# A change to a kernel

A Trainium2 kernel in Tile. Each change is traced through the code before it is run; then its result is given, and at the end why.

## The inputs

From the reference program:

~~~python
D_MODEL = 1024
BATCH = 1
SEQ = 1024
DEPTH = 1
N_META = 16
D_MIX = D_MODEL
EPS = 1e-6
DIFF_HEADS = 4
DIFF_QK_DIM = 64
DIFF_V_DIM = 2 * DIFF_QK_DIM
DIFF_WIDTH = DIFF_HEADS * DIFF_V_DIM
ATTN_BLOCK = 128
REL_BUCKETS = 32
REL_MAX_DIST = 128
HGRN_HEADS = 4
HGRN_EXPAND = 128
HGRN_WIDTH = D_MIX - DIFF_WIDTH
HGRN_HEAD_V = HGRN_WIDTH // HGRN_HEADS
HGRN_KDIM = HGRN_HEADS * HGRN_EXPAND
HGRN_CHUNK = 16
COL_SIZES = [DIFF_HEADS * 2 * DIFF_QK_DIM,
             DIFF_HEADS * 2 * DIFF_QK_DIM,
             DIFF_WIDTH,
             HGRN_KDIM,
             HGRN_KDIM,
             HGRN_WIDTH,
             HGRN_WIDTH]
IN_COLS = sum(COL_SIZES)
SPLITS = [int(s) for s in np.cumsum(COL_SIZES)[:-1]]
D_FF = 2816
CONV_WIDTH = 3
kernel_name = "hymba_diffattn_hgrn2_convffn_layer"
_drawn_inputs = setup_inputs
def setup_inputs(seed: int = 0) -> dict:
    key = jax.random.key(seed)
    ks = jax.random.split(key, 17)
    f32 = jnp.float32
    def nrm(k, shape, s):
        return jax.random.normal(k, shape, f32) * s
    def gain(k, shape):
        return 1.0 + 0.02 * jax.random.normal(k, shape, f32)
    return {
        "x": nrm(ks[0], (BATCH, SEQ, D_MODEL), 1.0),
        "meta_tokens": nrm(ks[1], (N_META, D_MODEL), 1.0),
        "rel_bias_table": nrm(ks[2], (REL_BUCKETS, DIFF_HEADS), 0.5),
        "hgrn_lb_logits": nrm(ks[3], (DEPTH + 1, HGRN_KDIM), 0.1),
        "ln_mix_pre": gain(ks[4], (DEPTH, D_MODEL)),
        "ln_mix_post": gain(ks[5], (DEPTH, D_MODEL)),
        "w_in": nrm(ks[6], (DEPTH, D_MODEL, IN_COLS), D_MODEL ** -0.5),
        "diff_lambda": nrm(ks[7], (DEPTH, 4, DIFF_QK_DIM), 0.1),
        "diff_subln": gain(ks[8], (DEPTH, DIFF_V_DIM)),
        "hgrn_gnorm": gain(ks[9], (DEPTH, HGRN_HEAD_V)),
        "w_out": nrm(ks[10], (DEPTH, D_MIX, D_MODEL), D_MIX ** -0.5),
        "ln_ffn_pre": gain(ks[11], (DEPTH, D_MODEL)),
        "ln_ffn_post": gain(ks[12], (DEPTH, D_MODEL)),
        "w_ffn_up": nrm(ks[13], (DEPTH, D_MODEL, 2 * D_FF), D_MODEL ** -0.5),
        "ffn_conv_w": nrm(ks[14], (DEPTH, CONV_WIDTH, 2 * D_FF), CONV_WIDTH ** -0.5),
        "ffn_conv_b": nrm(ks[15], (DEPTH, 2 * D_FF), 0.01),
        "w_ffn_down": nrm(ks[16], (DEPTH, D_FF, D_MODEL), D_FF ** -0.5),
    }
def setup_inputs(seed=0):
    import zlib
    import numpy as np
    out = dict(_drawn_inputs(seed))
    spreads = {}
    factors = {'ln_mix_post': 3.299,
     'diff_subln': 4.154,
     'hgrn_gnorm': 5.17,
     'ln_ffn_pre': 3.39,
     'ln_ffn_post': 4.999,
     'ffn_conv_b': 6.939}
    for name, (base, spread) in spreads.items():
        noise = np.random.default_rng([zlib.crc32(name.encode()), seed]).standard_normal(out[name].shape)
        drawn = base * np.exp(spread * noise) if base else spread * noise
        out[name] = __import__('jax').numpy.asarray(drawn.astype(out[name].dtype))
    for name, factor in factors.items():
        out[name] = (out[name] * factor).astype(out[name].dtype)
    return out
~~~

## The kernel

This version passes the check below. Parts that the changes do not touch are left out, as marked.

~~~python
import math
from contextlib import ExitStack, nullcontext
import concourse.bass as bass
import concourse.tile as tile
from concourse import mybir
from concourse._compat import with_exitstack
from concourse.masks import make_identity
F32 = mybir.dt.float32
F32R = mybir.dt.float32r
U8 = mybir.dt.uint8
AF = mybir.ActivationFunctionType
ALU = mybir.AluOpType
AX = mybir.AxisListType
PSUM = bass.MemoryType.PSUM
P = 128
META = 16
SEQ = 1024
L = META + SEQ
D = 1024
KD = D // P
DFF = 2816
NF = DFF // P
HEADS = 4
NBLK = 9
# ... lines 25 to 42 stand in the diff
    def __getattr__(self, name):
        call = getattr(self.engine, name)
        def issue(*args, **kw):
            ins = call(*args, **kw)
            return self.tc.keep_in_program_order(ins) if self.state["ordered"] else ins
        return issue
def interleave(dense, sides, fill, lead=0):
    sides = list(sides)
    live = True
    def feed(budget):
        nonlocal live
        while live and budget > 0:
            c = next(dense, False)
            if c is False:
                live = False
            elif c is None:
                return
            else:
                budget -= c
    feed(lead)
    while sides:
        for s in list(sides):
            c = next(s, False)
            if c is False:
                sides.remove(s)
                continue
            feed(fill * (c or 1))
    feed(1e12)
@with_exitstack
def layer_kernel(ctx: ExitStack, tc: tile.TileContext, x, meta, xt, relative, lbl, gpre, gpost, win,
# ... lines 73 to 75 left out
    V, A = Ordered(tc, nc.vector, state), Ordered(tc, nc.scalar, state)
    G = Ordered(tc, nc.gpsimd, state)
    T, SY = nc.tensor, nc.sync
    def pool(name, bufs, side="left", space=None):
        kw = {"side": side} if space is None else {"space": space}
# ... lines 81 to 85 left out
    A.preload_act_table_set("natural_log_exp_and_others")
    ctx.enter_context(tc.manual_schedule(engines={mybir.EngineType.PE}))
    c_cm, cp = pool("const", 1)
# ... lines 89 to 95 stand in the diff
    make_identity(nc, ident)
    eps = const([P, 1], "eps")
    G.memset(eps, EPS)
    one = const([P, 1], "one")
    G.memset(one, 1.0)
    lb = const([P, HEADS], "lb")
    omlb = const([P, HEADS], "omlb")
    nomlb = const([P, HEADS], "nomlb")
# ... lines 104 to 109 left out
    G.memset(m0.bitcast(F32), 0.0)
    m0_7 = const([P, 2, 1, 2], "m0_7", F32R)
    hsc = dp.tile([SEQ, D], F32, tag="hsc", name="hsc")
    gsc = dp.tile([DFF, SEQ], F32, tag="gsc", name="gsc")
    tsc = dp.tile([4, DFF // 2, 512], F32, tag="tsc", name="tsc")
# ... lines 115 to 123 stand in the diff
        A.copy(hi, raw)
        with nullcontext() if after is None else tc.issue_after(after.ins):
            low = (eng or G).tensor_tensor(lo, raw, hi.bitcast(F32), op=ALU.subtract)
        if eng in (None, G):
            lows.append(low)
        return low
    def load_split(src, name, where=None, bufs=4):
        raw = wp.tile([P, 512], F32, tag="wr", name=f"wr_{name}", bufs=WR)
        hi = (where or wp).tile([P, 512], F32R, tag="wh", name=f"wh_{name}", bufs=bufs)
        lo = (where or wp).tile([P, 512], F32R, tag="wl", name=f"wl_{name}", bufs=bufs)
        last_load.append(SY.dma_start(raw, src))
        split(hi, lo, raw)
        return hi, lo
    def rstd_of(dst, ss, n):
        A.activation(dst, ss, AF.Ln, bias=eps[: dst.shape[0]], scale=1.0 / n)
        return A.activation(dst, dst, AF.Exp, scale=-0.5)
    mx_cm, mxp = pool("mix", 1)
    MIX = {"X0": 2064, "X1": 2176, "X2": 2080}
    def mix_tile(tag, dt, name):
        return mxp.tile([P, MIX[tag]], dt, tag=tag, name=name)
    def gap(where, name, n):
        where.tile([P, n // 4], F32, tag=name, name=name, bufs=1)
    def long_tile(name):
        return mix_tile("X0", F32, name)
    def parts_tile(name):
        return mxp.tile([P, 2, 384], F32R, tag="ms", name=f"ms{name}", bufs=2)
    def parts_store(k, b0, b1, m, off):
        n = b1 - b0
        for l in range(2):
# ... lines 153 to 160 stand in the diff
            kk = k + NF // 2 * r
            return wdown[P * kk: P * (kk + 1), 512 * c: 512 * (c + 1)]
        def add(j, k, src):
            with tc.issue_after(lows[-1].ins):
                G.dma_start(tsc[j][P * k: P * (k + 1)], src, accum_op=ALU.add, max_dma_last_dim=512)
        def copies(k):
            for j, r, c in ((0, 0, 1), (2, 1, 1), (1, 1, 1), (3, 1, 0)):
                with tc.issue_after(last_load[-1].ins):
# ... lines 169 to 172 left out
        stages = ((0, copies), (1, firsts), (2, lambda k: add(1, k, tsc[0][P * k: P * (k + 1)])),
                  (3, lambda k: add(3, k, tsc[1][P * k: P * (k + 1)])))
# ... lines 175 to 177 left out
                if rest == 0 and 0 <= k < NF // 2:
                    do(k)
            yield
# ... lines 181 to 208 stand in the diff
    xr = []
# ... lines 210 to 231 stand in the diff
            r = rows(i)
            if i in on_vector:
                V.tensor_tensor(x_rows[i][:r], x_rows[i][:r], x_rows[i][:r], op=ALU.mult)
                V.reduce_sum(ss[:r, c:c + 1], x_rows[i][:r], axis=AX.X)
            else:
                A.activation(x_rows[i][:r], x_rows[i][:r], AF.Square, accum_out=ss[:r, c:c + 1])
        rstd_of(ss, ss, D)
        res = {}
        for c, i in enumerate(blks):
            r = rows(i)
            res[i] = zp.tile([P, P], F32, tag="dg", name=f"dg{i}", bufs=3)
            if i in (1, 2, 3, 6):
                A.mul(res[i], ident, ss[:, c:c + 1])
            else:
                V.tensor_scalar(res[i][:r, :r], ident[:r, :r], ss[:r, c:c + 1], None, ALU.mult)
        return res
    def x_spread(g, stats):
        pt = ps_m(f"prs{g}")
        o = 0
        for i in range(*GROUPS[g]):
            r = rows(i)
            T.matmul(pt[:, o:o + r], ones[:r], stats[i][:r, :r], start=True, stop=True)
            o += r
        return pt[:, :o]
# ... lines 256 to 264 stand in the diff
        SY.dma_start(sub8, subln)
        V.tensor_scalar(sub8, sub8, 0.8, None, ALU.mult)
        SY.dma_start(gn, gnorm)
        SY.dma_start(cwt, cw)
        SY.dma_start(cbt, cb)
        lmx = zp.tile([P, HEADS], F32, tag="lmx", name="lmx", bufs=1)
# ... lines 271 to 300 left out
        pt = ps_m(f"pb{h}")
# ... lines 302 to 307 left out
    def to_nat(dst, srcT, b0, b1, name):
        pt = ps_m(f"pn_{name}")
        j0 = max(b0, 1)
        off = start(j0) - start(b0)
# ... lines 312 to 319 left out
    def sigmoid(dst, e, src):
        A.activation(e, src, AF.Exp, scale=-1.0)
        V.tensor_scalar(e, e, BIG, None, ALU.min)
        A.activation(e, e, AF.Ln, bias=one)
        A.activation(dst, e, AF.Exp, scale=-1.0)
    late = []
    carry = []
    halved = [None]
    ends = {}
    def carried():
# ... lines 330 to 341 stand in the diff
        def ev_f(g, b0, b1, t0, t1, pt):
            fs = t["f"][:, t0:t1]
            sigmoid(fs, t["kr"][:, t0:t1], pt)
            A.activation(t["kr"][:, t0:t1], fs, AF.Identity, bias=omlb[:, h:h + 1], scale=nomlb[:, h:h + 1])
            A.activation(fs, fs, AF.Identity, bias=lb[:, h:h + 1], scale=omlb[:, h:h + 1])
        def ev_q(g, b0, b1, t0, t1, pt):
            A.mul(t["q"][:, t0:t1], pt, 128 ** -0.5)
        def ev_i(g, b0, b1, t0, t1, pt):
            ht = hp.tile([P, 384], F32, tag="ht", name=f"ht{h}_{g}", bufs=3)
            A.copy(ht[:, : t1 - t0], pt)
            late.append((t["vn"], ht, b0, b1, f"vh{h}_{g}"))
# ... lines 353 to 362 stand in the diff
    def hgrn_head(t, done=None):
        h, f, kr, vn = t["h"], t["f"], t["kr"], t["vn"]
        big = range(1, NBLK)
# ... lines 366 to 372 stand in the diff
            pr = src.rearrange("p (b two) -> p b two", two=2)
            halved[0] = G.tensor_tensor(dst, pr[:, :, 0], pr[:, :, 1], op=ALU.mult)
        halve(f, t1)
        halve(t1, t2)
        def diag():
            pt = ps_m(f"pd{h}")
# ... lines 379 to 387 left out
        def level(lev):
# ... lines 389 to 415 left out
            if lev == 2:
                off = 0
                for src, w in ((t2, 130), (None, 65), (None, 32), (None, 16), (None, 8)):
                    src = tree[-1] if w != 32 else tree[-1][:, 1:]
# ... lines 420 to 435 left out
            else:
                for g in range(4):
                    gs = slice(32 * g, 32 * g + 32)
                    ends["a"] = A.copy(am[gs, :8, gs], a32[gs])
        diag()
        yield 3
        for lev in range(1, 8):
            level(lev)
# ... lines 444 to 450 stand in the diff
            pt = ps_m(f"pk{nm}")
            nn = 3 if b1 < NBLK else 2
            for c in range(nn):
                T.transpose(pt[:, c * P:(c + 1) * P], kr[:, start(b0 + c):start(b0 + c) + P], ident)
            A.copy(kn[:, :nn], pt[:, : nn * P].rearrange("p (n c) -> p n c", c=P))
            yield
            pu = ps_m(f"pu{nm}")
# ... lines 458 to 474 left out
            on, ss = norm_tiles(nm)
            for c in range(3):
                A.activation(on[:, c], po[:, c * P:(c + 1) * P], AF.Square, accum_out=ss[:, c:c + 1])
            t0, t9 = start(b0), start(b1 - 1) + P
            tail = normed(4 + h, b0, po[:, : 3 * P].rearrange("p (n c) -> p n c", n=3), on, ss, P, 3, gn, nm, q(t0, t9), t["gate"][:, t0:t9])
            next(tail)
            yield
            if b1 == NBLK and done is None:
                carry.append(tail)
                return
# ... lines 485 to 490 stand in the diff
                if 0 <= step - g:
                    next(chains[g], None)
            yield 2.5
# ... lines 494 to 496 left out
    def norm_tiles(nm):
        return (hp.tile([P, 3, P], F32, tag="on", name=f"on{nm}", bufs=2),
                hp.tile([P, 8], F32, tag="nss", name=f"nss{nm}", bufs=2))
    def normed(k, b0, src, on, ss, C, n, gain, nm, raw=None, gate=None):
# ... lines 501 to 508 left out
        pt = ps_m(f"ss{nm}")
        W = start(b0 + n - 1) + rows(b0 + n - 1) - start(b0)
# ... lines 511 to 513 left out
        if gate is None:
            raw = on.rearrange("p n c -> p (n c)")[:, :W]
# ... lines 516 to 521 left out
        if b0 == 0:
            hl = [m0_7[:, l, 0] if k == KD - 1 else m0[:, 32 * l + 2 * k:32 * l + 2 * k + 2] for l in range(2)]
            halves(hl[0], hl[1], slice(META - 2, META))
        first = max(b0, 1)
# ... lines 526 to 535 left out
    def attn_in(h):
        qs = [ap_.tile([P, L], F32R, tag=f"q{m}", name=f"q{m}_{h}") for m in range(2)]
        ks = [ap_.tile([P, L], F32R, tag=f"k{m}", name=f"k{m}_{h}") for m in range(2)]
        vn = ap_.tile([P, NBLK, P], F32, tag="avn", name=f"avn{h}")
        G.memset(vn[:, 0], 0.0)
        rr = ap_.tile([P, 256], F32, tag="rr", name=f"rr{h}")
        own = [slice(0, 64), slice(64, 128)]
        oth = [slice(64, 128), slice(0, 64)]
        def ev_q(g, b0, b1, t0, t1, pt):
            for m in range(2):
                A.mul(qs[m][own[m], t0:t1], pt[own[m]], 0.125)
            for m in range(2):
                V.scalar_tensor_tensor(qs[m][oth[m], t0:t1], pt[own[m]], 0.125, qs[m][own[m], t0:t1].bitcast(F32), ALU.mult, ALU.subtract)
        def ev_k(g, b0, b1, t0, t1, pt):
            for m in range(2):
                A.copy(ks[m][own[m], t0:t1], pt[own[m]])
            for m in range(2):
                V.tensor_tensor(kl[m][own[m], t0:t1], pt[own[m]], ks[m][own[m], t0:t1].bitcast(F32), op=ALU.subtract)
            for m in range(2):
                A.copy(ks[m][oth[m], t0:t1], ks[m][own[m], t0:t1].bitcast(F32))
        def ev_v(g, b0, b1, t0, t1, pt):
# ... lines 557 to 563 stand in the diff
        pend = {}
        def scores(i):
            r = rows(i)
            q0 = start(i)
            W = q0 + r
            nm = f"{h}_{i}"
            pb = ap_.tile([P, 2, L], F32, tag="pb", name=f"pb{nm}", bufs=2)
# ... lines 571 to 617 left out
        def values(i):
            r = rows(i)
            q0 = start(i)
            W = q0 + r
            nm = f"{h}_{i}"
            pb = pend.pop(i)
            pieces = [list(range(j, min(j + 4, i + 1))) for j in range(0, i + 1, 4)]
            ats = []
            for pi, blks in enumerate(pieces):
# ... lines 627 to 635 left out
                lo = 1 if pi == 0 else 0
# ... lines 637 to 641 left out
        def apply(i):
            r = rows(i)
            q0 = start(i)
            W = q0 + r
# ... lines 646 to 656 left out
            on, ss, i0 = pend["on"]
# ... lines 658 to 671 left out
        for i in range(NBLK):
            if i + 2 < NBLK:
                ahead = scores(i + 2)
                yield next(ahead)
            yield from apply(i)
            if i + 2 < NBLK:
                yield from ahead
            if i + 2 == NBLK:
                yield 2
# ... lines 681 to 707 stand in the diff
    def load_raw(j, c):
        if j == 2:
            raws[j, c] = zp.tile([P, 512], F32, tag=f"wv{c}", name=f"wv{c}", bufs=1)
        else:
            raws[j, c] = wp.tile([P, 512], F32, tag="wr", name=f"wr_{tiles[j][1]}_{c}", bufs=WR)
        SY.dma_start(raws[j, c], win[tiles[j][0]][:, 512 * c: 512 * (c + 1)])
    for i in (1, 0, 2):
        load_x(i)
    open_xt(1)
    load_raw(0, 0)
    load_xt(0, 0, 4)
    SY.dma_start(gcol, gpre)
    load_raw(1, 0)
# ... lines 721 to 729 stand in the diff
    for c in range(2):
        for j in range(3):
            if j < 2:
                parts[j][c] = tuple(wp.tile([P, 512], F32R, tag=t, name=f"{t}_{tiles[j][1]}_{c}", bufs=4) for t in ("wh", "wl"))
            else:
                parts[j][c] = third[c][:, 0], third[c][:, 1]
    def w_hi(j, c, eng):
        (eng.copy if eng is A else eng.tensor_copy)(parts[j][c][0], raws[j, c])
# ... lines 738 to 758 stand in the diff
            T.matmul(pt[:, :P], ones, ones, start=True, stop=True)
    warm = ps_m("warm")
    keep_busy(warm, WARM)
    stats = x_stats(0, (0,))
    spread = {0: x_spread(0, stats)}
    keep_busy(warm, 4)
    w_hi(0, 0, G)
    w_lo(0, 0, G)
# ... lines 767 to 777 left out
    for k in range(4):
        x_lo(0, k, V)
    for c in range(2):
        w_lo(2, c, V)
    for k in range(4, KD):
        x_lo(0, k, V)
    for m in range(2):
        G.memset(az[m], 0.0)
# ... lines 786 to 814 stand in the diff
        x_norm(1, k, spread[1])
        x_hi(1, k)
    for k in range(KD):
        x_lo(1, k, G)
# ... lines 819 to 870 stand in the diff
    ident32 = hp.tile([P, 32], F32, tag="ident32", name="ident32")
    V.tensor_reduce(ident32, ident.rearrange("p (g j) -> p j g", g=4), axis=AX.X, op=ALU.add)
    am = hp.tile([P, NBLK, P], F32, tag="am", name="am")
# ... lines 874 to 883 stand in the diff
    wo_cm, wop = pool("wo", 7)
    ml_cm, mlp = pool("mixload", 1)
    y_cm, yp = pool("y0", 1)
    y0 = yp.tile([P, NBLK, 512], F32, tag="y0", name="y0")
    ssy = yp.tile([P, NBLK, 4], F32, tag="ssy", name="ssy")
    gpo0 = yp.tile([P, 512], F32, tag="gpo0", name="gpo0")
    wo_low = {}
    def load_wo(n):
        res = []
        for k in range(KD):
            raw = wp.tile([P, 512], F32, tag="wr", name=f"wor{n}_{k}", bufs=WR)
            last_load.append(SY.dma_start(raw, wout[P * k: P * (k + 1), 512 * n: 512 * (n + 1)]))
            if n == 0 and k < 2:
                hi = wp.tile([P, 512], F32R, tag="wh", name=f"woh{n}_{k}", bufs=4)
                lo = wp.tile([P, 512], F32R, tag="wl", name=f"wol{n}_{k}", bufs=4)
            elif k < 5 if n == 0 else k > 5:
                hi, lo = (wsp.tile([P, 512], F32R, tag="wd", name=f"wo{x}{n}_{k}") for x in "hl")
            else:
                hi = wop.tile([P, 512], F32R, tag="woh", name=f"woh{n}_{k}")
                lo = wop.tile([P, 512], F32R, tag="wol", name=f"wol{n}_{k}")
# ... lines 904 to 912 left out
    def out_part(m, py, wo, ks, first, last):
        r = m.shape[-1]
        for k in ks:
            hi, lo = wo[k]
# ... lines 917 to 923 left out
    def meta_part(py, wo, full):
        for k in range(KD - 1):
            hi, lo = wo[k]
# ... lines 927 to 960 left out
        py = ps_b(f"pz{p}")
        m = m0_7 if p == 0 else k7(p)
        for _ in out_part(m, py, wo0[KD - 1:], range(1), True, True):
# ... lines 964 to 970 left out
    def out_first():
# ... lines 972 to 974 left out
        for i, c in steps:
# ... lines 976 to 984 left out
            if i == 4 and c == 2:
                py = ps_in("py0_0")
                yield from meta_part(py, wo0, False)
                part = ap_.tile([P, L], F32, tag="q0", name="part")[:2, :512]
# ... lines 989 to 993 left out
    p_cm, pp = pool("ps3", 8, space=PSUM)
    def ps_b(name):
        return pp.tile([P, 512], F32, tag="b", name=name)
# ... lines 997 to 1006 left out
    raws, sums, made, marks = {}, {}, {}, {}
    def load_raw4(ft):
        raws.clear()
        for nm, m, c in (("11", ft, 0), ("22", ft + NF, 1), ("21", ft + NF, 0), ("12", ft, 1)):
# ... lines 1011 to 1014 left out
        sums[nm] = wp.tile([P, 512], F32, tag="wr", name=f"ws{nm}", bufs=WR)
        G.tensor_tensor(sums[nm], a, b, op=op)
# ... lines 1017 to 1037 left out
        where = swp if q % 2 else wp
        hi = where.tile([P, 512], F32R, tag="wh", name=f"uh{q}", bufs=4)
        lo = where.tile([P, 512], F32R, tag="wl", name=f"ul{q}", bufs=4)
        split(hi, lo, src, G if j % 2 == 0 and j and (ft > 1 or j != 4) else V, marks.get((ft - 1, 0)) if j == 1 else None)
        made[q] = (hi, lo)
    plain = {}
    def prep_plain():
        load_raw4(0)
        for j, nm in enumerate(("11", "12", "21", "22")):
            where = swp if j % 2 else wp
            hi = where.tile([P, 512], F32R, tag="wh", name=f"uh{nm}", bufs=4)
            lo = where.tile([P, 512], F32R, tag="wl", name=f"ul{nm}", bufs=4)
# ... lines 1050 to 1072 left out
    def post(i, py, free=None):
        r, t0 = tok(i)
# ... lines 1075 to 1080 left out
            a2 = bp.tile([P, D], F32, tag="a2", name=f"a2_{i}", bufs=1)
        tmp = qp.tile([P, 512], F32, tag="tmp", name=f"tmp{i}", bufs=1)
# ... lines 1083 to 1086 left out
        A.activation(s1, s1, AF.Ln, bias=ssy[:r, i, 0:1], scale=1.0 / D)
        A.activation(s1, s1, AF.Exp, scale=-0.5)
# ... lines 1089 to 1103 left out
        r, t0 = tok(i)
        a2 = a2t.pop(i)
        cs = slice(t0 - 14, t0 - 14 + r)
        for half in range(2):
# ... lines 1108 to 1120 left out
        tag, n, off = (tag + (8 * WN[p], 0)[len(tag) - 1:])[:3]
# ... lines 1122 to 1124 left out
        hi, lo = t_tiles(p, j, where, tag)
# ... lines 1126 to 1133 left out
        b11, b12, b21, b22 = (quarter(p, j) for j in (0, 7, 4, 6))
# ... lines 1135 to 1137 left out
        V.tensor_tensor(b12, b22, b12, op=ALU.subtract)
        V.tensor_tensor(b22, b22, b11, op=ALU.subtract)
# ... lines 1140 to 1145 left out
        V.tensor_tensor(b21, b21, b22, op=ALU.subtract)
# ... lines 1147 to 1150 left out
        for _ in out_part(*args):
# ... lines 1152 to 1155 left out
        py = ps_b(f"py1_{i}")
# ... lines 1157 to 1245 left out
        nm = f"{ft}_{p}"
# ... lines 1247 to 1249 left out
        pair = mxp.tile([P, 768], F32, tag="ms", name=f"xu_{nm}", bufs=2)
        x1, u2 = pair[:, :n], pair[:, WN[0]:WN[0] + n]
        u3 = xup.tile([P, WN[0]], F32, tag="u3", name=f"u3_{nm}")[:, :n]
        def mm(j, pt, first):
            hi, lo = made[7 * ft + j]
            th, tl = tt[p][j]
            for k in range(4):
                s = slice(P * k, P * (k + 1))
                T.matmul(pt, hi[:, s], th[:, k], start=(first and k == 0), stop=False, skip_group_check=True)
                T.matmul(pt, hi[:, s], tl[:, k], start=False, stop=False, skip_group_check=True)
                T.matmul(pt, lo[:, s], th[:, k], start=False, stop=(k == 3), skip_group_check=True)
        pa = bank(f"pa{nm}")[:, :n]
# ... lines 1262 to 1264 left out
        pb = bank(f"pb{nm}")[:, :n]
        mm(1, pb, True)
        marks[ft, p] = marks["last"] = V.tensor_tensor(u2, pb, x1, op=ALU.add)
        yield
        pc = bank(f"pc{nm}")[:, :n]
# ... lines 1270 to 1272 left out
        V.tensor_tensor(u3, pb, x1, op=ALU.add)
        marks["last"] = V.tensor_tensor(uu[:, n:2 * n], pc, u3, op=ALU.add)
# ... lines 1275 to 1279 left out
        marks["last"] = V.tensor_tensor(uu[:, :n], pb, x1, op=ALU.add)
        yield
        mm(6, pc, False)
        marks["last"] = V.tensor_tensor(ug[:, n:2 * n], pc, u2, op=ALU.add)
# ... lines 1284 to 1294 left out
    for _ in range(3):
# ... lines 1296 to 1314 left out
    for _ in p0:
        pass
    for _ in p1:
# ... lines 1318 to 1320 left out
    NH = NF // 2
    LOOK = 3
    ORDER = (1, 2, 5, 6, 3, 7, 4)
    keep, ready = {}, {}
# ... lines 1325 to 1359 left out
        nm = f"{pr}_{k}"
# ... lines 1361 to 1363 left out
        wh = wp.tile([P, 512], F32R, tag="wh", name=f"wh{nm}", bufs=4)
        wl = wp.tile([P, 512], F32R, tag="wl", name=f"wl{nm}", bufs=4)
# ... lines 1366 to 1394 left out
    x1 = ep.tile([P, 4, 512], F32, tag="e0", name="x1")
    u2 = ep.tile([P, 4, 512], F32, tag="e1", name="u2")
# ... lines 1397 to 1412 left out
    def mms(i, m, cs=slice(0, 512)):
        pr, k = steps[i]
        gh, gl, wh, wl = ready[i]
        s = slice(P * m, P * (m + 1))
        py, wh, wl = banks[pr][m][:, cs], wh[:, cs], wl[:, cs]
# ... lines 1418 to 1422 left out
        sq = wp.tile([P, 512], F32, tag="wr", name=f"sq{m}_{c}", bufs=WR)
        A.activation(sq, src, AF.Square, accum_out=ssd[:, m, c:c + 1])
    def rstd(m, c):
        s_ = ssd[:, m, c:c + 1]
        A.activation(s_, s_, AF.Ln, bias=ssd[:, m, 1 - c:2 - c], scale=1.0 / D)
        A.activation(s_, s_, AF.Exp, scale=-0.5)
# ... lines 1429 to 1431 left out
        A.activation(s_, s_, AF.Identity, bias=eps, scale=1.0 / D)
    def evac(pr, m, py):
        if pr == 1:
            A.copy(x1[:, m], py)
        elif pr == 2:
            V.tensor_tensor(c11[:, m], py, x1[:, m], op=ALU.add)
            squares(c11[:, m], m, 0)
            as_bias(m, 0)
            G.tensor_tensor(c11[:, m], c11[:, m], gfo[:, :512], op=ALU.mult)
        elif pr == 5:
            A.copy(x5[:, m], py)
        elif pr == 6:
            V.tensor_tensor(u2[:, m], py, x1[:, m], op=ALU.subtract)
        elif pr == 3:
            c = u2[:, m]
            V.tensor_tensor(c, c, py, op=ALU.subtract)
            squares(c, m, 1)
            s_ = rstd(m, 1)
            hh = fp.tile([P, D], F32, tag="hh", name=f"hh{m}", bufs=2)
            SY.dma_start(hh, hsc[P * m: P * (m + 1), :])
            V.scalar_tensor_tensor(hh[:, :512], c11[:, m], s_, hh[:, :512], ALU.mult, ALU.add)
            G.tensor_tensor(c, c, gfo[:, 512:], op=ALU.mult)
            V.scalar_tensor_tensor(hh[:, 512:], c, s_, hh[:, 512:], ALU.mult, ALU.add)
            SY.dma_start(out[P * m: P * (m + 1), :], hh)
        elif pr == 7:
            V.tensor_tensor(x1[:, m], py, x1[:, m], op=ALU.subtract)
            c = x5[:, m]
            V.tensor_tensor(c, x1[:, m], c, op=ALU.subtract)
            squares(c, 4 + m, 1)
            as_bias(4 + m, 1)
            G.tensor_tensor(c, c, gfo[:, 512:], op=ALU.mult)
        else:
            c = x1[:, m]
            V.tensor_tensor(c, py, c, op=ALU.subtract)
            squares(c, 4 + m, 0)
            V.tensor_tensor(c, c, gfo[:, :512], op=ALU.mult)
            s_ = rstd(4 + m, 0)
            hh = hhs[m]
            V.scalar_tensor_tensor(hh[:, :512], c, s_, hh[:, :512], ALU.mult, ALU.add)
            A.mul(x5[:, m], x5[:, m], s_)
            G.tensor_tensor(hh[:, 512:], hh[:, 512:], x5[:, m], op=ALU.add)
            SY.dma_start(out[P * (4 + m): P * (5 + m), :], hh)
    def last_rows():
        parts = slice(0, 256), slice(256, 512)
        part = ssd[:, 0, 0:1]
        s_ = ssd[:, 7, 0:1]
        for q, cs in enumerate(parts):
# ... lines 1479 to 1482 left out
            sq = wp.tile([P, 512], F32, tag="wr", name=f"sq7_{2 + q}", bufs=WR)
# ... lines 1484 to 1493 left out
        for cs in parts:
# ... lines 1495 to 1561 left out
def kernel(**inputs):
# ... lines 1563 to 1567 left out
    feed, args = {}, []
    for name in _NAMES:
        a = arrays[name]
        feed[f"in_{name}_dram"] = a
        args.append(nc.dram_tensor(f"in_{name}_dram", a.shape, mybir.dt.from_np(a.dtype), kind="ExternalInput").ap())
    args.append(nc.dram_tensor("out_0_dram", (SEQ, D), F32, kind="ExternalOutput").ap())
# ... lines 1574 to 1577 left out
~~~

## The check

Each version is built for the chip and then run in the instruction-level simulator with its race detector on. The run must end, and the outputs must be finite and agree with the reference within bounds. A version can fail by a data race, a semaphore race, a deadlock, NaN or inf, wrong values, a read of memory that it has not written, or a refusal by the build. The simulator fills memory that was never written with NaN and refuses most reads of bytes that still belong to an earlier tile. Tile gives a tile its slot at its first write; tiles of one tag take their slots in the order in which the code first writes them, while other ready work may be reordered; a deadlock over slots is found when the kernel is built.

## Change 1, to the kernel above

~~~diff
--- before.py
+++ after.py
@@ -25,18 +25,19 @@
 EPS = 1e-6
 BIG = 9.0e18
 NEG = -3.0e38
-GROUPS = [(0, 3), (3, 6), (6, 9)]
+GROUPS = [(0, 3), (3, 5), (5, 7), (7, 9)]
+CHAINS = [(0, 3), (3, 6), (6, 9)]
+HW = 256
 WN = [258, 256]
 C0 = [0, 514]
 FA, FH, FO = 840, 800, 740
 WR = 4
 WARM = 26
+FLUSH = 10
 def start(i):
     return 0 if i == 0 else META + P * (i - 1)
 def rows(i):
     return META if i == 0 else P
-def place(t):
-    return t + (0 if t < start(3) else 16)
 class Ordered:
     def __init__(self, tc, engine, state):
         self.tc, self.engine, self.state = tc, engine, state
@@ -89,7 +90,7 @@
     w_cm, wp = pool("weights", 1, "right")
     d_cm, dp = pool("scratch", 1, space=bass.MemoryType.DRAM)
     p_cm, pp = pool("ps0", 1, space=PSUM)
-    deep = {"ip": 3, "m": 5}
+    banks_of = {"ip": ("ip", 3), "m": ("m", 5)}
     def const(shape, name, dt=F32):
         return cp.tile(shape, dt, tag=name, name=name)
     ident = const([P, P], "ident")
@@ -115,9 +116,11 @@
     msc = dp.tile([NBLK, P, 2, KD * P], F32, tag="msc", name="msc")
     rsc = dp.tile([HEADS, P * 384], F32, tag="rsc", name="rsc")
     def ps_in(name):
-        return pp.tile([P, 512], F32, tag="ip", name=name, bufs=deep["ip"])
+        tag, n = banks_of["ip"]
+        return pp.tile([P, 512], F32, tag=tag, name=name, bufs=n)
     def ps_m(name):
-        return pp.tile([P, 512], F32, tag="m", name=name, bufs=deep["m"])
+        tag, n = banks_of["m"]
+        return pp.tile([P, 512], F32, tag=tag, name=name, bufs=n)
     def ps_s(name):
         return pp.tile([P, 2, 512], F32, tag="S", name=name)
     def split(hi, lo, raw, eng=None, after=None):
@@ -153,8 +156,15 @@
             SY.dma_start(msc[b0:b1, :, l, P * k:P * k + P].rearrange("b p c -> p b c"),
                          m[:, l, off:off + P * n].bitcast(F32).rearrange("p (b c) -> p b c", c=P))
     at_cm, atp = pool("at", 1)
-    gap(atp, "edge", 64)
-    ahi, alo = (atp.tile([P, KD, P * NBLK], F32R, tag=t, name=t) for t in ("ahi", "alo"))
+    gap(atp, "edge", 320)
+    def halves_tile(tag, shape):
+        return [atp.tile([P] + shape, F32R, tag=f"{tag}{x}", name=f"{tag}{x}") for x in "hl"]
+    left = halves_tile("g0", [KD, META + 2 * P]), halves_tile("g1", [KD, HW])
+    op = {nm: halves_tile(nm, [KD // 2, HW]) for nm in ("b11", "b21", "b22", "b12")}
+    def act(l, k, g):
+        if g < 2:
+            return left[g][l][:, k]
+        return op[f"b{1 + k // 4}{g - 1}"][l][:, k % 4]
     last_load, lows = [], []
     def down_sums():
         def quarter_of(k, r, c):
@@ -181,28 +191,115 @@
     wd_sums = down_sums()
     at_p_cm, ap_ = pool("attn", 1, "right")
     z_cm, zp = pool("pre", 2, "right")
-    def load_m(m, name, where=None, bufs=4):
-        return [load_split(win[m][:, 512 * c: 512 * (c + 1)], f"{name}_{c}", where, bufs) for c in range(2)]
-    def proj_group(g, parts, name, evac):
+    def span(g):
         b0, b1 = GROUPS[g]
-        t0, t1 = start(b0), start(b1 - 1) + P
-        n = t1 - t0
-        pt = ps_in(f"pi_{name}_{g}")
+        return start(b0), start(b1 - 1) + P
+    feed = {"load": iter(()), "split": iter(())}
+    raw_of, part_of = {}, {}
+    def load_next():
+        key = next(feed["load"], None)
+        if key is not None:
+            m, c = key
+            raw_of[key] = wp.tile([P, 512], F32, tag="wr", name=f"wr_{m}_{c}", bufs=WR)
+            last_load.append(SY.dma_start(raw_of[key], win[m][:, 512 * c: 512 * (c + 1)]))
+    def slot(name):
+        return tuple(wp.tile([P, 512], F32R, tag=t, name=f"{t}_{name}", bufs=4) for t in ("wh", "wl"))
+    def split_next():
+        entry = next(feed["split"], None)
+        if entry is not None:
+            key, keep = entry
+            part_of[key] = slot(f"{key[0]}_{key[1]}")
+            split(*part_of[key], raw_of[key])
+            if not keep:
+                del raw_of[key]
+                load_next()
+    def feed_of(items):
+        keys = [((m, c), len(ms) == 2) for ms, *_ in items for m in ms for c in range(2)]
+        feed.update(load=iter([k for k, _ in keys]), split=iter(keys))
+    def step(pt, w, a, first, last):
+        cost = max(115.0, 0.42 * pt.shape[-1])
+        for n, (x, y) in enumerate(((0, 0), (0, 1), (1, 0))):
+            T.matmul(pt, w[x], a[y], start=(first and n == 0), stop=(last and n == 2), skip_group_check=True)
+            yield cost
+    def plain(pt, ws, g, half=lambda: None):
         for k in range(KD):
-            yield from proj_step(pt[:, :n], parts, k, t0, t1, lambda: evac(g, b0, b1, t0, t1, pt[:, :n]))
-    def proj_step(pt, parts, k, t0, t1, evac):
-        cost = max(115.0, 0.42 * (t1 - t0))
-        hi, lo = parts[k // 4]
-        s = slice(P * (k % 4), P * (k % 4 + 1))
-        ts = slice(place(t0), place(t0) + t1 - t0)
-        T.matmul(pt, hi[:, s], ahi[:, k, ts], start=(k == 0), stop=False)
-        yield cost
-        T.matmul(pt, hi[:, s], alo[:, k, ts], start=False, stop=False)
-        yield cost
-        T.matmul(pt, lo[:, s], ahi[:, k, ts], start=False, stop=(k == KD - 1))
-        if k == KD - 1:
-            evac()
-        yield cost
+            w = [x[:, P * (k % 4): P * (k % 4 + 1)] for x in ws[k // 4]]
+            yield from step(pt, w, [act(l, k, g) for l in range(2)], k == 0, k == KD - 1)
+            if k == 3:
+                half()
+    def product(pt, w, a, first, last):
+        for k in range(4):
+            yield from step(pt, [x[:, P * k: P * (k + 1)] for x in w], [y[:, k] for y in a], first and k == 0, last and k == 3)
+    def bank(name, n=HW):
+        return ps_in(f"pi_{name}")[:, :n]
+    def left_chunk(g, ws, name, evac, half=lambda: None):
+        t0, t1 = span(g)
+        pt = bank(f"{name}_{g}", t1 - t0)
+        yield from plain(pt, ws, g, half)
+        evac(g, *GROUPS[g], t0, t1, pt)
+    def two(ms, names, evacs):
+        (mA, mB), (nA, nB), (eA, eB) = ms, names, evacs
+        a1, a2 = (part_of.pop((mA, c)) for c in range(2))
+        b1, b2 = (part_of.pop((mB, c)) for c in range(2))
+        r11, r12, r21, r22 = (raw_of.pop((m, c)) for m in ms for c in range(2))
+        G.tensor_tensor(r22, r21, r22, op=ALU.add)
+        G.tensor_tensor(r21, r11, r21, op=ALU.subtract)
+        G.tensor_tensor(r11, r22, r11, op=ALU.subtract)
+        G.tensor_tensor(r12, r12, r11, op=ALU.subtract)
+        sums = {}
+        def prepare(j, raw):
+            sums[j] = slot(f"s{j}_{mA}")
+            split(*sums[j], raw, V)
+            load_next()
+        x1, u2, w5 = (tmp[:, HW * n: HW * (n + 1)] for n in range(3))
+        yield from left_chunk(0, (a1, a2), nA, eA)
+        pa = bank(f"{nA}_a")
+        yield from product(pa, a1, op["b11"], True, True)
+        A.copy(x1, pa)
+        yield from left_chunk(1, (a1, a2), nA, eA, lambda: prepare(2, r11))
+        yield from product(pa, a2, op["b21"], False, True)
+        eA(2, 5, 7, *span(2), pa)
+        prepare(1, r22)
+        yield from left_chunk(0, (b1, b2), nB, eB)
+        pb = bank(f"{nB}_b")
+        yield from product(pb, sums[2], op["t2"], True, True)
+        V.tensor_tensor(u2, pb, x1, op=ALU.add)
+        prepare(3, r21)
+        pc = bank(f"{nB}_c")
+        yield from product(pc, sums[1], op["t1"], True, True)
+        V.tensor_tensor(w5, pc, u2, op=ALU.add)
+        prepare(4, r12)
+        yield from left_chunk(1, (b1, b2), nB, eB, split_next)
+        pd = bank(f"{nB}_d")
+        yield from product(pd, sums[3], op["t3"], True, True)
+        V.tensor_tensor(w5, pd, w5, op=ALU.add)
+        split_next()
+        yield from product(pc, sums[4], op["b22"], False, True)
+        V.tensor_tensor(x1, pc, u2, op=ALU.add)
+        eA(3, 7, 9, *span(3), x1)
+        split_next()
+        yield from product(pd, b2, op["t4"], False, True)
+        V.tensor_tensor(u2, pd, u2, op=ALU.add)
+        eB(2, 5, 9, span(2)[0], L, tmp[:, HW:])
+        split_next()
+    def one_tile(ms, names, evacs):
+        (m,), (name,), (evac,) = ms, names, evacs
+        w1, w2 = ws = [part_of.pop((m, c)) for c in range(2)]
+        x1 = tmp[:, :HW]
+        yield from left_chunk(0, ws, name, evac)
+        pa = bank(f"{name}_a")
+        yield from product(pa, w1, op["b11"], True, True)
+        A.copy(x1, pa)
+        yield from left_chunk(1, ws, name, evac)
+        yield from product(pa, w2, op["b21"], False, True)
+        evac(2, 5, 7, *span(2), pa)
+        pb = bank(f"{name}_b")
+        yield from product(pb, w1, op["t1"], True, False)
+        yield from product(pb, w2, op["b22"], False, True)
+        V.tensor_tensor(x1, pb, x1, op=ALU.add)
+        evac(3, 7, 9, *span(3), x1)
+        split_next()
+        split_next()
     gcol = zp.tile([P, KD], F32, tag="gcol", name="gcol", bufs=1)
     ones = zp.tile([P, P], F32, tag="ones", name="ones", bufs=1)
     G.memset(ones, 1.0)
@@ -210,22 +307,16 @@
     def open_xt(g):
         b0, b1 = GROUPS[g]
         w = KD * (start(b1 - 1) + P - start(b0))
-        raw = mix_tile("X1", F32, "xr0") if g == 0 else zp.tile([P, w], F32, tag=f"xr{g}", name=f"xr{g}", bufs=1)
+        raw = mix_tile("X1", F32, "xr0") if g == 0 else zp.tile([P, KD * HW], F32, tag=f"xr{g}", name=f"xr{g}", bufs=1)
         xr.append(raw[:, :w].rearrange("p (k t) -> p k t", k=KD))
-    def span(g):
-        b0, b1 = GROUPS[g]
-        return start(b0), start(b1 - 1) + P
     def load_xt(g, k0, k1):
         t0, t1 = span(g)
         SY.dma_start(xr[g][:, k0:k1], xt[:, KD * t0 + (t1 - t0) * k0:KD * t0 + (t1 - t0) * k1].rearrange("p (k t) -> p k t", k=k1 - k0))
-    def cols(g):
-        t0, t1 = span(g)
-        return slice(place(t0), place(t0) + t1 - t0)
     def load_x(i):
         SY.dma_start(x_rows[i][: rows(i)], meta if i == 0 else x[P * (i - 1): P * i, :])
     def x_stats(g, on_vector=()):
         blks = range(*GROUPS[g])
-        ss = zp.tile([P, 3], F32, tag="ss", name=f"ss{g}", bufs=3)
+        ss = zp.tile([P, 3], F32, tag="ss", name=f"ss{g}", bufs=3)[:, :len(blks)]
         if g == 0:
             V.memset(ss, 1.0)
         for c, i in sorted(enumerate(blks), key=lambda b: b[1] == 0):
@@ -256,9 +347,9 @@
     def x_norm(g, k, pt):
         return V.scalar_tensor_tensor(xr[g][:, k], xr[g][:, k], gcol[:, k:k + 1], pt, ALU.mult, ALU.mult)
     def x_hi(g, k):
-        return A.copy(ahi[:, k, cols(g)], xr[g][:, k])
+        return A.copy(act(0, k, g), xr[g][:, k])
     def x_lo(g, k, eng):
-        return eng.tensor_tensor(alo[:, k, cols(g)], xr[g][:, k], ahi[:, k, cols(g)].bitcast(F32), op=ALU.subtract)
+        return eng.tensor_tensor(act(1, k, g), xr[g][:, k], act(0, k, g).bitcast(F32), op=ALU.subtract)
     def smalls():
         lg = zp.tile([P, 2, HEADS], F32, tag="lg", name="lg", bufs=1)
         SY.dma_start(lg, lbl)
@@ -330,12 +421,16 @@
         tails = list(carry)
         carry.clear()
         return tails
+    def hgrn_tiles(h):
+        return [((16 + h, 12 + h),), ((20 + h, 24 + h),)]
+    def attn_tiles(h):
+        return [((4 + h, h),), ((8 + h,),)]
     def hgrn_in(h):
         t = {
             "f": hp.tile([P, L], F32, tag="f", name=f"f{h}"),
             "kr": hp.tile([P, L], F32, tag="kr", name=f"kr{h}"),
             "vn": hp.tile([P, NBLK, P], F32, tag="vn", name=f"vn{h}"),
-            "q": long_tile(f"hq{h}")[:, :L],
+            "q": hp.tile([P, L], F32, tag="hq", name=f"hq{h}"),
             "h": h,
         }
         G.memset(t["vn"][:, 0], 0.0)
@@ -353,10 +448,10 @@
         def ev_g(g, b0, b1, t0, t1, pt):
             if g == 0:
                 t["gate"] = hp.tile([P, L], F32, tag="gate", name=f"gate{h}")
-            s = hp.tile([P, 384], F32, tag="sg", name=f"sg{h}_{g}")[:, : t1 - t0]
+            s = hp.tile([P, 512], F32, tag="sg", name=f"sg{h}_{g}")[:, : t1 - t0]
             sigmoid(s, s, pt)
             V.tensor_tensor(t["gate"][:, t0:t1], pt, s, op=ALU.mult)
-        return t, [(16 + h, f"hf{h}", ev_f), (12 + h, f"hq{h}", ev_q), (20 + h, f"hi{h}", ev_i), (24 + h, f"hg{h}", ev_g)]
+        return t, [((16 + h, 12 + h), (f"hf{h}", f"hq{h}"), (ev_f, ev_q)), ((20 + h, 24 + h), (f"hi{h}", f"hg{h}"), (ev_i, ev_g))]
     def flush():
         while late:
             to_nat(*late.pop(0))
@@ -366,7 +461,7 @@
         t1 = hp.tile([P, L // 2], F32, tag="tt", name=f"tt{h}")
         t2 = hp.tile([P, 384], F32, tag="ht", name=f"t2{h}", bufs=3)[:, : L // 4]
         tree = [f, t1, t2]
-        a32 = hp.tile([P, 384], F32, tag="sg", name=f"a32{h}")[:, :256].rearrange("p (n c) -> p n c", n=8)
+        a32 = hp.tile([P, 512], F32, tag="sg", name=f"a32{h}")[:, :256].rearrange("p (n c) -> p n c", n=8)
         def q(t0, t1_):
             return t["q"][:, t0:t1_]
         def halve(src, dst):
@@ -444,7 +539,7 @@
             yield 3
         states = {0: None}
         def chain(g):
-            b0, b1 = GROUPS[g]
+            b0, b1 = CHAINS[g]
             blks = range(b0, b1)
             nm = f"{h}_{g}"
             kn = hp.tile([P, 3, P], F32, tag="ht", name=f"kn{nm}", bufs=3)
@@ -485,6 +580,7 @@
             yield from tail
             if done is not None:
                 done.update(blks)
+        flush()
         chains = [chain(g) for g in range(3)]
         for step in range(6):
             for g in range(3):
@@ -557,7 +653,7 @@
             vt = ap_.tile([P, 384], F32, tag="vt", name=f"vt{h}_{g}", bufs=1)
             A.copy(vt[:, : t1 - t0], pt)
             late.append((vn, vt, b0, b1, f"va{h}_{g}"))
-        return (qs, ks, vn, rr), [(h, f"dq{h}", ev_q), (4 + h, f"dk{h}", ev_k), (8 + h, f"dv{h}", ev_v)]
+        return (qs, ks, vn, rr), [((4 + h, h), (f"dk{h}", f"dq{h}"), (ev_k, ev_q)), ((8 + h,), (f"dv{h}",), (ev_v,))]
     def attn(h, tens):
         qs, ks, vn, rr = tens
         SY.dma_start(rr, rsc[h][127:127 + P * 383].rearrange("(p c) -> p c", c=383)[:, :256])
@@ -681,27 +777,26 @@
             if i + 1 < NBLK:
                 yield from values(i + 1)
         carry.append(pend.pop("tail"))
-    def dense(tiles, preload=None, side=iter(())):
-        parts = preload
-        for idx, (m, name, evac) in enumerate(tiles):
-            if parts is None:
-                parts = load_m(m, name)
-            nxt = load_m(tiles[idx + 1][0], tiles[idx + 1][1]) if idx + 1 < len(tiles) else None
-            next(side, None)
-            for g in range(3):
-                for step, c in enumerate(proj_group(g, parts, name, evac)):
-                    if step == (8 if idx or g else 14):
-                        flush()
-                    yield c
-            parts = nxt
-    t_a, tiles = attn_in(0)
+    def dense(items, side=iter(())):
+        age = 0
+        for ms, names, evacs in items:
+            for _ in ms:
+                next(side, None)
+            for c in (two if len(ms) == 2 else one_tile)(ms, names, evacs):
+                age = age + 1 if late else 0
+                if age == FLUSH:
+                    flush()
+                    age = 0
+                yield c
+    t_a, ((_, _, (ev_k0, ev_q0)), (_, _, (ev_v0,))) = attn_in(0)
+    tiles = (0, "dq0", ev_q0), (4, "dk0", ev_k0), (8, "dv0", ev_v0)
     third = [ap_.tile([P, 4, 512], F32R, tag="pb", name=f"w3{c}", bufs=2) for c in range(2)]
     far = [mix_tile("X0", F32, "x0")]
     open_xt(0)
     far.append(mix_tile("X2", F32, "x2"))
     slots = [t[:, D * n:D * n + D] for t in far for n in range(2)]
-    spare = zp.tile([P, KD * 3 * P], F32, tag="xr2", name="xm", bufs=1)
-    x_rows = {0: spare[:, :D], 5: spare[:, D:2 * D]}
+    spare = zp.tile([P, KD * HW], F32, tag="xr3", name="xm", bufs=1)
+    x_rows = {0: zp.tile([P, D], F32, tag="xm0", name="xm0", bufs=1), 5: spare[:, :D]}
     for n, i in enumerate((1, 2, 3, 4, 6, 7, 8)):
         x_rows[i] = slots[n % 4]
     raws, parts = {}, [[None, None] for _ in range(3)]
@@ -721,9 +816,9 @@
     load_xt(0, 4, 8)
     for j, c in ((0, 1), (1, 1), (2, 0), (2, 1)):
         load_raw(j, c)
-    for i in (3, 4, 5):
+    for i in (3, 4):
         load_x(i)
-    bias = spare[:64, 2 * D:2 * D + 388]
+    bias = spare[:64, D:D + 388]
     SY.dma_start(bias, relative)
     for c in range(2):
         load_xt(1, 4 * c, 4 * c + 4)
@@ -738,21 +833,26 @@
     def w_lo(j, c, eng):
         eng.tensor_tensor(parts[j][c][1], raws[j, c], parts[j][c][0].bitcast(F32), op=ALU.subtract)
     class Kinds:
-        def __init__(self, j, g, bank):
+        def __init__(self, j, g, bank, after=None):
             self.j, self.g = j, g
             self.t0, self.t1 = span(g)
-            self.cs = cols(g)
-            self.pt = bank(f"pi_{tiles[j][1]}_{g}")[:, : self.t1 - self.t0]
-            self.n = 0
-        def mm(self, k, w, a):
-            T.matmul(self.pt, parts[self.j][k // 4][w][:, P * (k % 4): P * (k % 4 + 1)], a[:, k, self.cs],
-                     start=(self.n == 0), stop=(self.n == 3 * KD - 1))
+            self.b0, self.b1 = GROUPS[g]
+            n = self.t1 - self.t0
+            self.all = bank(f"pi_{tiles[j][1]}_{g}") if after is None else after.all
+            o = 0 if after is None else HW
+            self.pt, self.n, self.opens = self.all[:, o:o + n], 0, after is None
+            self.whole = self.pt
+            if after is not None:
+                self.whole, self.b0, self.t0 = self.all, after.b0, after.t0
+        def mm(self, k, w, l):
+            T.matmul(self.pt, parts[self.j][k // 4][w][:, P * (k % 4): P * (k % 4 + 1)], act(l, k, self.g),
+                     start=(self.opens and self.n == 0), stop=(self.n == 3 * KD - 1), skip_group_check=True)
             self.n += 1
-        def part(self, half, w, a):
+        def part(self, half, w, l):
             for k in range(4 * half, 4 * half + 4):
-                self.mm(k, w, a)
+                self.mm(k, w, l)
         def out(self):
-            tiles[self.j][2](self.g, *GROUPS[self.g], self.t0, self.t1, self.pt)
+            tiles[self.j][2](self.g, self.b0, self.b1, self.t0, self.t1, self.whole)
     state["ordered"] = True
     def keep_busy(pt, n):
         for _ in range(n):
@@ -786,29 +886,36 @@
     tbb = bias_casts(bias)
     stats = x_stats(1)
     tbb = tbb, one_hot(bias)
+    for i in (5, 6):
+        load_x(i)
+    open_xt(2)
+    for c in range(2):
+        load_xt(2, 4 * c, 4 * c + 4)
+    for i in (7, 8):
+        load_x(i)
     dq, dk, dv = first = [Kinds(j, 0, ps_in) for j in range(3)]
     for k in range(4):
-        dq.mm(k, 0, ahi)
-        dq.mm(k, 1, ahi)
-        dk.mm(k, 0, ahi)
+        dq.mm(k, 0, 0)
+        dq.mm(k, 1, 0)
+        dk.mm(k, 0, 0)
     for kd in (dq, dk):
-        kd.part(1, 0, ahi)
-    dk.part(0, 1, ahi)
+        kd.part(1, 0, 0)
+    dk.part(0, 1, 0)
     def low_parts(*ks):
         for k in ks:
             for kd in (dq, dk):
-                kd.mm(k, 0, alo)
+                kd.mm(k, 0, 1)
     for kd in (dq, dk):
-        kd.part(1, 1, ahi)
+        kd.part(1, 1, 0)
     for half in range(2):
-        dv.part(half, 0, ahi)
+        dv.part(half, 0, 0)
     low_parts(0, 1, 2, 3)
     for half in range(2):
-        dv.part(half, 1, ahi)
+        dv.part(half, 1, 0)
     low_parts(4, 5, 6, 7)
     spread[1] = x_spread(1, stats)
     for half in range(2):
-        dv.part(half, 0, alo)
+        dv.part(half, 0, 1)
     x_norm(1, 0, spread[1])
     x_hi(1, 0)
     for k in range(1, KD):
@@ -819,52 +926,92 @@
     second = [Kinds(j, 1, ps_m) for j in range(3)]
     for k in range(KD):
         for kd in second:
-            kd.mm(k, 0, ahi)
-            kd.mm(k, 1, ahi)
+            kd.mm(k, 0, 0)
+            kd.mm(k, 1, 0)
         if k == 5:
             bias_table(0, *tbb)
-    for i in (6, 7, 8):
-        load_x(i)
-    open_xt(2)
+    stats = x_stats(2)
+    open_xt(3)
     for c in range(2):
-        load_xt(2, 4 * c, 4 * c + 4)
-    stats = x_stats(2)
+        load_xt(3, 4 * c, 4 * c + 4)
     for kd in first:
         kd.out()
     spread[2] = x_spread(2, stats)
     for k in range(KD):
-        last_norm = x_norm(2, k, spread[2])
-        last_hi = x_hi(2, k)
+        x_norm(2, k, spread[2])
+        x_hi(2, k)
         x_lo(2, k, G)
     for kd in second:
         for half in range(2):
-            kd.part(half, 0, alo)
+            kd.part(half, 0, 1)
         if kd is second[0]:
             flush()
+    stats = x_stats(3)
+    for kd in second:
         kd.out()
-    dq, dk, dv = [Kinds(j, 2, ps_in) for j in range(3)]
-    for kd in (dq, dk):
-        for k in range(KD):
-            kd.mm(k, 0, ahi)
-            kd.mm(k, 1, ahi)
+    dq, dk = third = [Kinds(j, 2, ps_in) for j in range(2)]
+    for k in range(KD):
+        for kd in third:
+            kd.mm(k, 0, 0)
+            kd.mm(k, 1, 0)
+    spread[3] = x_spread(3, stats)
+    for k in range(KD):
+        last_norm = x_norm(3, k, spread[3])
+        last_hi = x_hi(3, k)
+        x_lo(3, k, G)
+    flush()
+    for kd in third:
+        for half in range(2):
+            kd.part(half, 0, 1)
     for h in range(1, HEADS):
         bias_table(h, *tbb)
-    flush()
-    for kd in (dq, dk):
+    items = []
+    for h in range(HEADS):
+        items += [hgrn_tiles(h)] if h == 0 else [attn_tiles(h), hgrn_tiles(h)]
+    feed_of([item for group in items for item in group])
+    for _ in range(4):
+        load_next()
+    fourth = [Kinds(kd.j, 3, None, kd) for kd in third]
+    for kd in fourth:
+        for k in range(KD):
+            kd.mm(k, 0, 0)
+            kd.mm(k, 1, 0)
+    for kd in fourth:
         for half in range(2):
-            kd.part(half, 0, alo)
+            kd.part(half, 0, 1)
         kd.out()
-    for w, a in ((0, ahi), (1, ahi), (0, alo)):
-        for half in range(2):
-            dv.part(half, w, a)
-    dv.out()
+    f2, f3 = xr[2], xr[3]
+    G.tensor_tensor(f2[:, :4], f3[:, :4], f2[:, :4], op=ALU.subtract)
+    V.tensor_tensor(f3[:, :4], f3[:, 4:], f3[:, :4], op=ALU.subtract)
+    V.tensor_tensor(f3[:, 4:], f3[:, 4:], f2[:, :4], op=ALU.subtract)
+    for _ in range(4):
+        split_next()
+    G.tensor_tensor(f2[:, 4:], f2[:, 4:], f3[:, 4:], op=ALU.subtract)
+    for g, b in ((2, ps_in), (3, ps_m)):
+        dv = Kinds(2, g, b)
+        for w, l in ((0, 0), (1, 0), (0, 1)):
+            for half in range(2):
+                dv.part(half, w, l)
+            if w:
+                flush()
+        dv.out()
+    def shared(tag, off, name):
+        t = mix_tile(tag, F32R, name)[:, off:off + 2 * D].rearrange("p (l k c) -> p l k c", l=2, k=4)
+        return [t[:, l] for l in range(2)]
+    op["t2"] = shared("X1", 112, "t2")
+    op["t1"] = shared("X2", 32, "t1")
+    op["t4"] = shared("X0", 0, "t4")
+    op["t3"] = halves_tile("b12", [KD // 2, HW])
+    for nm, src in (("t2", f3[:, 4:]), ("t1", f2[:, :4]), ("t3", f3[:, :4]), ("t4", f2[:, 4:])):
+        split(*op[nm], src, V)
+    tmp = atp.tile([P, 3 * HW], F32, tag="tmp", name="tmp")
     state["ordered"] = False
     with tc.issue_after(last_norm.ins), tc.issue_after(last_hi.ins):
         smalls()
         lam_terms()
     close(z_cm, p_cm)
     p_cm, pp = pool("ps", 2, space=PSUM)
-    deep.update(ip=2, m=2)
+    banks_of.update(ip=("x", 4), m=("x", 4))
     h_cm, hp = pool("hgrn", 1, "right")
     mask = hp.tile([P, 5, 16], U8, tag="mask", name="mask")
     SY.dma_start(mask, masks)
@@ -874,10 +1021,10 @@
     G.memset(am, 0.0)
     for h in range(HEADS):
         t_h, tiles_h = hgrn_in(h)
-        interleave(dense(tiles_h, None, wd_sums), [attn(h, t_a)] + carried(), FA, 1500)
+        interleave(dense(tiles_h, wd_sums), [attn(h, t_a)] + carried(), FA, 1500)
         if h < HEADS - 1:
             t_a, tiles_a = attn_in(h + 1)
-            interleave(dense(tiles_a, None, wd_sums), [hgrn_head(t_h)] + carried(), FH, 1500)
+            interleave(dense(tiles_a, wd_sums), [hgrn_head(t_h)] + carried(), FH, 1500)
     close(at_cm)
     ws_cm, wsp = pool("wosplit", 6)
     gap(wsp, "gap0", 384)
~~~

### Trace

1. The hunks, in order.
- Constants: `GROUPS` becomes four token groups of 272, 256, 256 and 256 columns. `CHAINS` keeps the old three. `HW = 256`, `FLUSH = 10`; `place` is removed.
- `deep` becomes `banks_of`; `ps_in` and `ps_m` take tag and depth from it.
- Pool `at`: `ahi/alo` replaced by `g0`, `g1` and `b11, b21, b22, b12` in hi/lo pairs, reached through `act`.
- A weight feed (`load_next`, `split_next`, tags `wr`, `wh`, `wl`) and the products `two` and `one_tile` on `tmp`.
- `xr{g}` are 2048 wide; `ss` is sliced; `x_hi/x_lo` write through `act`.
- `q` moves from X0 to a new tag `hq`; `sg` grows to 512; a `flush()` precedes the chains.
- `dense` flushes by `age`.
- Prologue: `spare` on tag `xr3`, new `xm0`, four groups, `Kinds(after=)`, operands t1 to t4, `tmp`.
- Main phase: one PSUM tag `x` of depth 4.

2. `act`. For g=2, k=0..3 gives `b11` and k=4..7 gives `b21`. For g=3 it gives `b12` and `b22`. All four are written by `x_hi/x_lo` of groups 2 and 3 before any product. `x_stats` gets 2 blocks for g≥1 and `x_spread` returns 256 columns, matching `xr[g][:, k]`.

3. Algebra of the operands.
- `f2[:4] = B12−B11 = t1`.
- `f3[:4] = B22−B12 = t3`.
- `f3[4:] = B22−t1 = t2`.
- `f2[4:] = B21−t2 = t4`.
- Weights: `r22 = A21+A22 = S1`, `r21 = A11−A21 = S3`, `r11 = S1−A11 = S2`, `r12 = A12−S2 = S4`.
- `x1 = A11·B11`. `pa` then adds `A12·B21` and gives C11.
- `u2 = S2·t2 + x1`.
- `x1 = S1·t1 + S4·B22 + u2` gives C12.
- `w5 = S1·t1 + u2 + S3·t3`. With scalars the A21 terms are (B12−B11)+(B22−B12+B11)−(B22−B12) = B12, so this is C22.
- `u2 += S3·t3 + A22·t4`. The A21 terms are t2−t3 = B11 and the A22 terms are t2+t4 = B21, so this is C21.
- `tmp[:, HW:]` holds u2 then w5, the tokens of groups 2 then 3.
- `one_tile`: `w1·t1 + w2·b22 + x1 = w1·B12 + w2·B22`.

The arithmetic holds.

4. Accumulation bits. `pa`, `pc` and `pd` each own a bank and reopen with `first=False` after a synchronised read, so the bits stay set and they add. In `fourth`, `opens` is False and the output goes to columns 256..511. The Trainium skill, PSUM page, states that `first_mm` clears the bits of the whole bank, and that a later matmul without it overwrites where the bit is clear. The `third` group cleared them and wrote only columns 0..255, so the first `fourth` matmul overwrites.

5. Slot of `xr3`. `spare` holds row block 5 and `bias`. Both are read by `x_stats(2)`, `bias_casts` and `one_hot` before `open_xt(3)`. `bias_table` later uses `tbb`; the lines that build it are left out. Slots 0..3 serve blocks 1..4 and are reloaded with 6, 7, 8 after `x_stats(0)` and `x_stats(1)`. X0, X1 and X2 pass to t4, t2 and t1 after `x_stats(3)`. The sizes fit: 112+2048 ≤ 2176, 32+2048 = 2080, 2048 ≤ 2064. t3 takes tag `b12` after the last `dv` group. Nothing in the main phase reads `op["b12"]`.

6. `wh/wl` in the prologue. The four `split_next()` calls need the slots of dq0 and dk0, which `fourth` frees just before. The `dv` weights sit on tag `pb`. Inside `two`, `prepare(2)` takes a1's slot at the half of `left_chunk(1)`. `prepare(1)` takes a2's slot after `product(pa, a2…)`. Later requests take the slots of s2, s1, b1, s3, s4 and b2, each after its last matmul. `wr` stays at 4, since each `prepare` frees one raw and loads one.

7. Evacuations with 512 columns. `eB(2, 5, 9, …, tmp[:, HW:])` is 512 wide, so eB must accept it. eB is `ev_q` or `ev_g`, and `sg` is now 512. `ev_i` and `ev_v` (384 wide) only see 272 or 256. For attention, eB is `ev_q`:
`V.scalar_tensor_tensor(qs[m][oth[m], …], pt[own[m]], 0.125, qs[m][own[m], …], …)`.
With `pt` now in SBUF, both inputs start at `own[m]`, so the start partitions are equal. `ev_k` on `x1` has the same property. In `ev_q` only the output starts elsewhere.

8. Tag `vt`, `bufs=1`, in `one_tile`. Each `ev_v` needs the previous `vt` read by `to_nat` in `flush`. After g0's evacuation come 36 steps, so age 10 flushes it. After g1, `product(pa, w2, b21)` gives 12 steps and flushes at 10. After g2 come 24 steps. After g3 the item ends with an entry in `late`. `interleave` runs `feed(1e12)` to the end, and the next `dense` restarts `age` at 0. The flush then comes at step 10 of the next `dense`, inside the 1500 lead: 10 × 115 = 1150 < 1500. That is before `attn` is first stepped, so `vn` blocks 7 and 8 are written in time.

9. `ht` and HGRN. In the second pair, `ev_i` for g3 is followed by 12 steps of `product(pd, b2, t4)`, which flush it. `late` is empty when `hgrn_head` allocates `t2` on `ht`. `hq` has one slot; its head ends before the next `hgrn_in`, apart from a carried tail. That tail holds `q(t0, t9)` and `gate` while `ev_q` of the next head writes `hq` after 96 matmul steps. The tail is a side of that same `interleave`. Where it reads `raw` is left out.

10. PSUM tag `x`, depth 4, beside `S` (2 × 2 banks), totals 8 banks. The dense stream holds `pa` across `left_chunk(1)` (2 banks), and holds `pc` and `pd` together (2). During `left_chunk(1)` for B it holds `pc` plus one. A flush adds `pn`, making 3 briefly. A side's bank makes 4. If the sides hold two banks at such a point, a fifth tile must wait for a release. TensorE is in manual order, and `pa` or `pc` is released only by later matmuls. A release by ScalarE or VectorE evacuation resolves such a wait. A cycle needs two side banks that both wait on later TensorE work. How long `po`, `pu` and the `apply` banks live is in lines left out.

11. Space, in bytes per partition.
- Old `at`: 64 + 2×36864 = 73792.
- New `at`: 320 + 17408 + 16384 + 32768 + 3072 = 69952, which is 3840 less.
- `hgrn` gains 4160 + 512 = 4672, a net +832 in the main phase.
- `pre`: old 2×12288 = 24576; new 3×8192 + 4096 = 28672, offset by the 3840 but for 256.

The total cannot be formed from the printed lines.

12. Weighing. The algebra, the slot order of `wh/wl/wr`, the PSUM bits and the `vt` flush all close on printed lines. The sums are taken in fp32 before the hi/lo split, so the extra rounding is small. The open points are a slot cycle on tag `x`, then space, and neither follows from what is printed. The riskiest new access is the read of `vn` blocks 7 and 8 after `one_tile`. It is closed by `if age == FLUSH: flush()` falling inside the 1500 lead. The forecast is a pass, with a build-time deadlock as the main alternative.

Verdict before the run: it passes the check (chance of passing: 62 in 100).

### Result

The version passed the check. It also gave the right result on a Trainium2 chip.

## Why change 1 passed

A near version read memory that it had not written, or went out of bounds:

~~~text
RuntimeError: Attempt to read data for sbuf tensor ss1_264 (id: 70) accessed memory that's partially uninitialized
~~~

From that version to this one:

~~~diff
--- before.py
+++ after.py
@@ -317,5 +317,5 @@
     def x_stats(g, on_vector=()):
         blks = range(*GROUPS[g])
-        ss = zp.tile([P, 3], F32, tag="ss", name=f"ss{g}", bufs=3)
+        ss = zp.tile([P, 3], F32, tag="ss", name=f"ss{g}", bufs=3)[:, :len(blks)]
         if g == 0:
             V.memset(ss, 1.0)
~~~

The easiest break is in `x_stats`. `GROUPS` now gives groups 1 to 3 two blocks each, while the tile is still allocated `[P, 3]`. For g=1 (blocks 3 and 4), `accum_out=ss[:r, c:c + 1]` writes columns 0 and 1 only, and `V.memset(ss, 1.0)` runs only `if g == 0`. `rstd_of(ss, ss, D)` then reads all of `ss` in its `AF.Ln` activation.

The slice `[:, :len(blks)]` narrows `ss` to the written columns. In the near version column 2 of `ss1` is never written, which fits "`ss1_264` … partially uninitialized". The message names no instruction; the reader is likely that `Ln` activation, the first to read the whole tile: the `Exp` after it reads what `Ln` wrote, and the later reads take one column `c`. `x_stats(1)` is the first two-block group traced.

The rule comes from the message and the check: for an activation's input like this one, every byte the operand names must have been written, used later or not. The unsliced line also stands in the earlier passing kernel. There each group had three blocks, which filled all three columns, and in group 0 the memset covered the rows that block 0, with only 16 rows, leaves unwritten.

Only `ss[:, c:c + 1]` with c below `len(blks)` feeds `res[i]`, so the stray column would likely not alter results on a chip (not run).

The trace in hindsight. The pass rested on steps 3, 4, 6 and 8, whose counts hold (12 steps a product, 10 × 115 = 1150). The risk shown by the near version was only brushed: step 1 says "`ss` is sliced" and step 2 counts two blocks, but neither follows `rstd_of(ss, ss, D)` to column 2. Step 12 named the `vn` flush as riskiest instead.

Steps 5 (`tbb`), 9 (the tail's read of `hq`) and 10 (lifetimes of side banks) rested on left-out lines, and step 11 formed no total. The result settles these: the build found no slot cycle on tag `x`, the space fitted, and the values agreed.

To carry over. When a change makes groups of unequal size, check every fixed-width statistics tile that is written column by column: a later whole-tile read as an activation's input like this one, here `rstd_of(ss, ss, D)`, must name only written bytes, for example by a slice to the written columns or after a memset.
